# A change to a kernel

A Trainium2 kernel in raw Bass. Each change is traced through the code before it is run; then its result is given, and at the end why.

## The inputs

From the reference program:

~~~python
D_MODEL = 1024
BATCH = 1
SEQ = 1024
DEPTH = 1
DEC_BATCH = 8
DEC_SEQ = 4
PAST_LEN = 2048
PAGE_SIZE = 128
ATT_HEADS = 8
ATT_DH = 64
ATT_VD = 2 * ATT_DH
QK_WIDTH = ATT_HEADS * 2 * ATT_DH
ATT_WIDTH = ATT_HEADS * ATT_VD
ROPE_THETA = 10000.0
Q_BLOCK = 128
GM_GROUPS = 8
GM_CHUNK = 128
GM_WIDTH = 1024
GM_GC = GM_WIDTH // GM_GROUPS
SPLITS = (QK_WIDTH, 2 * QK_WIDTH, 2 * QK_WIDTH + ATT_WIDTH, 2 * QK_WIDTH + ATT_WIDTH + 2 * GM_WIDTH)
IN_WIDTH = SPLITS[-1] + 2 * D_MODEL
PEER_HEADS = 8
PEER_NKEYS = 128
PEER_EXPERTS = PEER_NKEYS * PEER_NKEYS
PEER_DKEY = 256
PEER_DHALF = PEER_DKEY // 2
PEER_TOPK = 16
PEER_TOK_BLOCK = 256
EPS = 1e-6
kernel_name = "hybrid_diffattn_gmlp_peer_step"
~~~

The reference program's inputs, by name, type and shape:

~~~text
x_prompt: float32 [1, 1024, 1024]
x_sample: float32 [8, 4, 1024]
cache_k: float32 [1, 160, 128, 8, 2, 64]
cache_v: float32 [1, 160, 128, 8, 128]
page_table: int32 [8, 16]
c_prompt: float32 [1, 1024]
c_sample: float32 [8, 1024]
w_ada: float32 [1, 1024, 6144]
b_ada: float32 [1, 6144]
norm1_g: float32 [1, 1024]
w_in: float32 [1, 1024, 7168]
q_norm_g: float32 [1, 64]
k_norm_g: float32 [1, 64]
lambda_q1: float32 [1, 64]
lambda_k1: float32 [1, 64]
lambda_q2: float32 [1, 64]
lambda_k2: float32 [1, 64]
subln_g: float32 [1, 128]
gm_v_norm_g: float32 [1, 128]
gm_ws: float32 [1, 8, 128, 128]
gm_bs: float32 [1, 8, 128]
w_att_out: float32 [1, 1024, 1024]
w_gm_out: float32 [1, 1024, 1024]
w_out: float32 [1, 1024, 1024]
norm2_g: float32 [1, 1024]
peer_w_q: float32 [1, 1024, 2048]
peer_subkeys: float32 [1, 8, 2, 128, 128]
peer_u: float32 [1, 16384, 1024]
peer_v: float32 [1, 16384, 1024]
~~~

## The kernel

This version passes the check below. Parts that the changes do not touch are left out, as marked.

~~~python
from contextlib import ExitStack
import concourse.bass as bass
from concourse import mybir
F32 = mybir.dt.float32
F32R = mybir.dt.float32r
U32 = mybir.dt.uint32
I32 = mybir.dt.int32
ALU = mybir.AluOpType
ACT = mybir.ActivationFunctionType
AX = mybir.AxisListType
P = 128
D = 1024
KD = D // P
NP = 1024
PT = NP // P
NSEQ, NDEC = 8, 4
NS = NSEQ * NDEC
NT = NP + NS
TILES = PT + 1
PAST, PAGE = 2048, 128
NPAGES = PAST // PAGE
H, DH, VD = 8, 64, 128
ZW = 7168
ZQ, ZK, ZV, ZU, ZGV, ZGA, ZGB = [D * n for n in range(7)]
CB = 512
# ... lines 26 to 29 left out
PH, NKEYS, TOPK = 8, 128, 16
SLOTS = PH * TOPK
# ... lines 32 to 43 left out
def front_phase(nc, g):
# ... lines 45 to 52 left out
    NM = CB // DH
    NG = CB // P
    BLOCKS = (4, 0, 5, 1, 10, 2, 8, 3, 11, 6, 9, 7, 12, 13)
    with ExitStack() as ctx:
        sb = lambda name, shape, dt=F32: ctx.enter_context(nc.sbuf_tensor(name, shape, dt))
# ... lines 58 to 71 left out
        ss = sb("z_sumsq", [P, NM])
# ... lines 73 to 76 left out
        vgain = sb("gate_v_gain", [P, P])
# ... lines 78 to 102 left out
        s_id, s_mp, s_sq, s_sqrt, s_rec, s_xn, s_h, s_ht, s_htc = [
# ... lines 104 to 129 left out
        NCONST = 16 * (2 * TILES + 3)
        with nc.Block() as block:
            @block.sync
            def _(sp):
# ... lines 134 to 144 left out
                def store(unit):
# ... lines 146 to 152 left out
                    if block in (2, 3, 4, 5):
                        keep = (g.o_kp, g.o_ks) if block < 4 else (g.o_vp, g.o_vs)
                        cols = slice(block % 2 * CB, (block % 2 + 1) * CB)
# ... lines 156 to 358 left out
            def _(dve):
# ... lines 360 to 363 left out
                for n in range(2):
                    nc.vector.tensor_tensor_reduce(lprod[:, n, :], lvec[:, 2 * n, :], lvec[:, 2 * n + 1, :], 1.0, 0.0,
                                                   ALU.mult, ALU.add, ldot[:, n:n + 1]).then_inc(s_ld, 1)
# ... lines 367 to 369 left out
                nc.vector.tensor_scalar(g.lam[:], ldif, LAMBDA_INIT, None, ALU.add).then_inc(s_lam, 1)
                dve.wait_ge(s_zero, 3)
                dve.wait_ge(s_gl, 64)
                def mod_rows(q):
# ... lines 374 to 379 left out
                    nc.vector.tensor_tensor(mod[:], ps_m[q], bias[:], ALU.add).then_inc(s_mod, 1)
                    if q != 1:
                        half = slice(64, 128) if q == 0 else slice(0, 64)
                        dve.wait_ge(s_mod, q + 1)
                        nc.vector.scalar_tensor_tensor(out=mod[half, :], in0=mod[half, :], scalar=1.0, in1=gain[half, :],
                                                       op0=ALU.add, op1=ALU.mult).then_inc(s_gain, 1)
                mod_rows(0)
                dve.wait_ge(s_mp, 32)
                def low_hT(t):
                    r = rows_of(t)
                    cols = slice(t * P, t * P + r)
                    dve.wait_ge(s_hth, t + 1)
                    nc.vector.tensor_tensor(hT[1][:, :, cols], ps_h[:].rearrange("p (k c) -> p k c", c=P)[:, :, 0:r],
                                            hT[0][:, :, cols].bitcast(F32), ALU.subtract).then_inc(s_htc, 1)
                for t in range(TILES):
                    r = rows_of(t)
                    m = modp if t < PT else mods
                    if t == PT:
                        dve.wait_ge(s_ms, 16 * 2 * NSEQ)
# ... lines 399 to 404 left out
                    nc.vector.tensor_tensor(h[0:r, t % 2, :], h[0:r, t % 2, :], m[0:r, 0, :], ALU.add).then_inc(s_h, 1)
# ... lines 406 to 408 left out
                dve.wait_ge(s_in, NCONST)
# ... lines 410 to 423 left out
                def step(kind, gain, t, j, raw, before):
# ... lines 425 to 432 left out
                    nc.vector.tensor_reduce(ss[0:r, 0:m], q3, AX.X, ALU.add).then_inc(s_ss, 1)
# ... lines 434 to 451 left out
                    dve.sem_inc(s_zo, 1)
# ... lines 453 to 458 left out
BANKS = 5
QB = 256
# ... lines 461 to 463 left out
def att_steps(p):
    return H * len(GROUPS_ATT[p]) + 7
# ... lines 466 to 472 stand in the diff
def spread(steps, others):
    out, n = [], 0
# ... lines 475 to 489 left out
def tail_phase(nc, g):
# ... lines 491 to 493 left out
    CH = 16
    QS = P // NS
    KS = SLOTS // QS
# ... lines 497 to 508 left out
    KP, VP = 4, 6
    SBANKS = 3
# ... lines 511 to 528 left out
    def units(kind, p, k):
# ... lines 530 to 554 left out
            if 25 <= k < 33:
                out += [("S", p, k - 25)]
        if kind == "satt":
            if k == 1:
                out += [("sq",)]
            if 0 <= k - 2 < 4 * NSEQ:
# ... lines 561 to 576 stand in the diff
    maxima, n = {}, 0
    for p in range(len(GROUPS_ATT)):
        for i in range(H * len(tiles_of(p))):
# ... lines 580 to 607 left out
    with ExitStack() as ctx:
        sb = lambda name, shape, dt=F32: ctx.enter_context(nc.sbuf_tensor(name, shape, dt))
        ident, mask, iota = sb("ident", [P, P]), sb("causal_mask", [P, P]), sb("iota16", [P, TOPK])
        hrow = sb("h2_rows", [P, 2, D])
# ... lines 612 to 614 left out
        top = sb("half_top", [P, HP, TOPK])
        topi, topf = sb("half_top_i", [P, HP, TOPK], U32), sb("half_top_f", [P, HP, TOPK])
        best, besti = sb("best", [P, PH, TOPK]), sb("best_i", [P, PH, TOPK], U32)
        part, partf = sb("best_part", [P, 2, SLOTS], U32), sb("best_part_f", [P, 2, SLOTS])
        key = sb("best_key", [P, 2, SLOTS])
        first, total, rec = sb("best_first", [P, PH]), sb("gate_sum", [P, PH]), sb("gate_rec", [P, PH])
# ... lines 621 to 627 stand in the diff
        a, ge, w = sb("a_now", [P, SLOTS]), sb("gelu_now", [P, SLOTS]), sb("w_now", [P, SLOTS])
        wcol = sb("w_columns", [P, P // 2 * 32 + 32])
        nmax, nbias, rsum = sb("neg_max", [P, 2, 2, 2]), sb("exp_bias", [P, 2, 2]), sb("row_sum", [P, 2, 2, 2])
        tot, rrec, coef = sb("row_total", [P, 4, 2]), sb("row_rec", [P, 4, 2]), sb("map2_coef", [P, 4])
        wsT, wsT_s = sb("wsT", [P, GROUPS, P]), sb("wsT_sample", [NS, GROUPS, NS])
        lower = rest[:, 0, :]
        gbias, gbias_s = sb("gate_bias", [P, GROUPS]), sb("gate_bias_sample", [NS, GROUPS])
        again = sb("subln_gain", [P, VD])
        vgain = sb("gate_v_gain_e", [P, P])
        hss, hsd, hrs = [sb(n, [P, 2, GROUPS]) for n in ("head_sumsq", "head_std", "head_rstd")]
# ... lines 638 to 643 stand in the diff
        def arena(*pieces):
            got = []
# ... lines 646 to 653 left out
        A, B, M, U, V, wr, kr, qTs, so = arena(
            ("turned_a", [P, KD, QB]), ("turned_b", [P, KD, QB]), ("mixed", [P, 2, D]), ("u_then_b", [P, 2, D]),
# ... lines 656 to 667 stand in the diff
        ps_t = ctx.enter_context(nc.psum_tensor("ps_turned", [P, CB], F32))
        ps_b = [ctx.enter_context(nc.psum_tensor(f"ps_bank{b}", [P, CB], F32))[:] for b in range(BANKS)]
        ps_b += [ps_y[:, 0:CB], ps_y[:, CB:D], ps_t[:]]
        s_full = [g.sem(f"bank{b}_filled") for b in range(BANKS + SBANKS)]
        s_taken = [g.sem(f"bank{b}_taken") for b in range(BANKS + SBANKS)]
# ... lines 673 to 683 left out
        s_w8 = [g.sem(f"m_weights{n}") for n in range(WR)]
        s_sst = [g.sem(f"m_scores_stored{n}") for n in range(2)]
# ... lines 686 to 693 stand in the diff
        s_in, s_zero, s_scl = [g.sem("f_" + n) for n in ("consts", "columns_zero", "scores_loaded")]
        s_h = [g.sem(f"f_h2_rows{n}") for n in range(2)]
# ... lines 696 to 702 left out
            g.sem("g_" + n) for n in ("dots", "gelu", "weights", "w_turned", "w_columns", "added", "gated", "y", "sample_w_turned")]
        s_x, s_st, s_g2 = [g.sem(n) for n in ("g_x2_loaded", "g_y_stored", "g_gate2_sample")]
# ... lines 705 to 711 stand in the diff
            eng.wait_ge(s_taken[place[unit][0]], place[unit][1] + 1)
        def bank(unit):
            return ps_b[place[unit][0]]
        def fills(ins, unit):
            ins.then_inc(s_full[place[unit][0]], 1)
        def takes(ins, unit):
            ins.then_inc(s_taken[place[unit][0]], 1)
        def open_bank(pe, unit):
            if place[unit][1] > 0:
                pe.wait_ge(s_taken[place[unit][0]], place[unit][1])
            return bank(unit)
        with nc.Block() as block:
            @block.sync
# ... lines 725 to 731 stand in the diff
                def qk_load(p, h):
                    n, tl = head_no(p, h), tiles_of(p)
# ... lines 734 to 779 left out
                def mix(m, k):
                    tl = PAIRS_MIX[m]
                    at = lambda a_, t, c=0: a_[t * P:t * P + rows(t), c:c + D]
                    if k == 0:
                        if m < PT // 2:
                            p = next(n for n, tiles in enumerate(GROUPS_ATT) if tl[0] in tiles)
                            for b in range(2):
                                sp.wait_ge(s_ast[b], 16 * (H // 2) * (p + 1))
                        else:
                            for b in range(2):
                                sp.wait_ge(s_sst2[b], 16 * H * NSEQ // 2)
# ... lines 791 to 817 left out
                    if k == 14:
# ... lines 819 to 822 left out
                        for dst, c in ((U[:, 0, :], 2), (U[:, 1, :], 3), (V[:, 0, :], 4)):
                            if m < PT // 2:
                                sp.dma_start(dst, g.mod[0:1, c * D:(c + 1) * D].broadcast_to([P, D])).then_inc(s_md, 16)
                            else:
                                for s in range(NSEQ):
                                    sp.dma_start(dst[s * NDEC:(s + 1) * NDEC],
                                                 g.mod[1 + s:2 + s, c * D:(c + 1) * D].broadcast_to([NDEC, D])).then_inc(s_md, 16)
# ... lines 830 to 839 left out
                    if 26 <= k < 34:
                        b = k - 26
                        taken(sp, ("S", m, b))
                        for i, t in enumerate(tl):
                            r = rows(t)
                            sp.dma_start(g.sc[t * P:t * P + r, b * QB:(b + 1) * QB], so[0:r, b % 2, i, :]).then_inc(s_sst[b % 2], 16)
                background = {"att": att, "mix": mix}
# ... lines 847 to 853 stand in the diff
                    sp.wait_ge(s_xst, 16 * 2 * min(2 * (f // 2 + 1), TILES))
                    if f < PT:
                        sp.dma_start(hrow[:, f % 2, :], g.h2[f * P:(f + 1) * P, :]).then_inc(s_h[f % 2], 16)
                    else:
                        for n in range(QS):
                            sp.dma_start(hrow[n * NS:(n + 1) * NS, f % 2, :], g.h2[NP:NT, :]).then_inc(s_h[f % 2], 16)
# ... lines 860 to 866 left out
                sp.dma_start(iota[:], g.iota16.broadcast_to([P, TOPK])).then_inc(s_in, 16)
                cols = slice(5 * D, 6 * D)
                sp.dma_start(g2[:], g.mod[0:1, cols].broadcast_to([P, D])).then_inc(s_in, 16)
# ... lines 870 to 881 left out
                def next_x2(d):
# ... lines 883 to 885 left out
                    if d + 1 == PT:
                        for j in range(GP4):
                            m = NS // GP4
                            sp.dma_start(xy[32 * j:32 * j + m, :], g.x2[NP + j * m:NP + (j + 1) * m, :]).then_inc(s_x, 16)
                            for n in range(2):
                                r = 32 * j + n * NDEC
                                sp.dma_start(g2[r:r + NDEC, :],
                                             g.mod[1 + 2 * j + n:2 + 2 * j + n, cols].broadcast_to([NDEC, D])).then_inc(s_g2, 16)
# ... lines 894 to 914 left out
            def _(pool):
# ... lines 916 to 925 left out
                def v_rows(t, i):
# ... lines 927 to 929 left out
                    other, slot, lap, used = v_place(n)
# ... lines 931 to 936 left out
                    pool.indirect_dma_start((vx if other else vr)[:, slot, :], None, g.peer_v,
                                            bass.IndirectOffsetOnAxis(ap=idxT[:, t % 3, k:k + 1], axis=0)).then_inc(
                                                (s_vx if other else s_vr)[slot], 16)
                nc.gpsimd.memset(eps[:], EPS).then_inc(s_eps, 1)
# ... lines 941 to 962 stand in the diff
                        pool.wait_ge(s_c, NCONST)
                        pool.dma_start(sqk, g.z[NP:NT, 0:2 * D].rearrange("t (n c) -> t n c", n=2)).then_inc(s_sq, 16)
                        new_values(0)
                        for n in range(KP):
# ... lines 967 to 971 left out
                    if 0 <= k - 3 < 4 * NSEQ:
                        for n in range(2 * (k - 3) + KP, 2 * (k - 3) + KP + 2):
                            if n < NSEQ * NPAGES // 2:
                                k_pair(n)
                    if 0 <= k - 10 < 4 * NSEQ:
                        for n in range(4 * (k - 10) + VP, 4 * (k - 10) + VP + 4):
                            if n < NSEQ * NPAGES:
# ... lines 979 to 994 stand in the diff
                    nu, nv = NU[t] if t <= PT else 0, NV[t - 1] if t else 0
                    for i in range(max(nu, nv)):
# ... lines 997 to 1001 left out
            def _(pe):
                pe.wait_ge(s_c, NCONST)
# ... lines 1004 to 1167 left out
                def satt(p, k):
                    if k == 1:
                        pe.wait_ge(s_sq, 16)
                        dst = open_bank(pe, ("sq",))
                        for n in range(2):
                            for h in range(H):
# ... lines 1174 to 1179 stand in the diff
                        if G % 4 == 0:
                            pe.wait_ge(s_qs, s + 1)
                        dst = open_bank(pe, ("ss", G))
# ... lines 1183 to 1197 stand in the diff
                                for j in range(4):
                                    h = 4 * hh + j
                                    last = nc.tensor.matmul(dst[32 * j:32 * (j + 1), 0:NDEC], qsel[:, s % 2, h, :],
                                                            qkT[:, 1, h, s * NDEC:(s + 1) * NDEC], start=hh == 0, stop=hh == 1)
                            fills(last, ("sn", s))
                    if k >= 8 and k % 4 == 0 and (k - 8) // 4 < NSEQ:
                        s = (k - 8) // 4
                        pe.wait_ge(s_sel, s + 1)
# ... lines 1206 to 1210 left out
                        dst = open_bank(pe, ("sb", s))
                        last = nc.tensor.matmul(dst[0:NDEC, 0:32], sprob[s % 2][:, PAST:PAST + NDEC], sel[:, s % 2, :], start=True, stop=True)
                        fills(last, ("sb", s))
                    y = k - 9
                    if 0 <= y < 4 * NSEQ:
                        s = y // 4
# ... lines 1217 to 1242 stand in the diff
                def turn_experts(f):
                    r = rows(f)
# ... lines 1245 to 1253 left out
                def add_rows(t, i):
                    m = NV[t] // GP4
                    four = [v_place(V0[t] + i + j) for j in range(GP4)]
                    for other, slot, lap, _ in four:
                        pe.wait_ge((s_vx if other else s_vr)[slot], 16 * lap)
                    if i == 0 and t > 0:
                        pe.wait_ge(s_gy, t)
                    if i % NS == 0:
                        pe.wait_ge(s_wc, WQ * t + i // NS + 1)
# ... lines 1263 to 1285 left out
            def _(act):
                act.wait_ge(s_eps, 1)
                def copy(dst, src, unit):
                    takes(nc.scalar.activation(dst, src, ACT.Copy), unit)
# ... lines 1290 to 1338 left out
                def early_mix(m, k):
# ... lines 1340 to 1355 left out
                    if k == 11:
                        for i, t in enumerate(tl):
                            act.wait_ge(s_hss, norm["a", t])
                            nc.scalar.activation(hsd[:, i, :], hss[:, i, :], ACT.Sqrt, bias=eps[:, :], scale=1.0 / VD).then_inc(s_hsd, 1)
# ... lines 1360 to 1365 left out
                def mix(m, k):
# ... lines 1367 to 1376 left out
                    if k == 2:
                        for i, t in enumerate(tl):
                            r = rows(t)
                            act.wait_ge(s_hss, norm["a", t])
                            nc.scalar.activation(hsd[0:r, i, :], hss[0:r, i, :], ACT.Sqrt, bias=eps[0:r, :], scale=1.0 / VD).then_inc(s_hsd, 1)
# ... lines 1382 to 1407 left out
                    if 25 <= k < 33:
                        b, r = k - 25, rows(tl[-1])
                        filled(act, ("S", m, b))
                        if b >= 2:
                            act.wait_ge(s_sst[b % 2], 16 * (4 * tl[0] + len(tl) * (b // 2)))
                        copy(so[0:r, b % 2, 0:len(tl), :], bank(("S", m, b)).rearrange("p (i n) -> p i n", i=2)[0:r, 0:len(tl), :], ("S", m, b))
                def satt(p, k):
                    if k == 1:
                        filled(act, ("sq",))
                        copy(spare[:, AT:AT + 2 * H * NS], bank(("sq",)), ("sq",))
                    G = k - 2
                    if 0 <= G < 4 * NSEQ:
                        s = G // 4
                        filled(act, ("ss", G))
                        if G % 4 == 0 and s >= 2:
                            filled(act, ("sb", s - 2))
                        copy(sprob[s % 2][:, (G % 4) * CB:(G % 4 + 1) * CB], bank(("ss", G)), ("ss", G))
                    if k >= 6 and (k - 6) % 4 == 0 and (k - 6) // 4 < NSEQ:
                        s = (k - 6) // 4
                        act.wait_ge(s_snb, s + 1)
                        nc.scalar.activation(sprob[s % 2][:], sprob[s % 2][:], ACT.Exp, bias=snb[:, s % 2:s % 2 + 1], scale=SCALE,
                                             accum_out=sse[:, s % 2:s % 2 + 1]).then_inc(s_se, 1)
                    if k >= 8 and k % 4 == 0 and (k - 8) // 4 < NSEQ:
# ... lines 1431 to 1437 stand in the diff
                background = {"att": att, "mix": mix, "satt": satt}
                for kind, p, k in FRONT:
                    background[kind](p, k)
                def gate_exp(f):
                    r = rows(f)
                    act.wait_ge(s_df, f + 1)
                    nc.scalar.activation(best[0:r], best[0:r], ACT.Exp).then_inc(s_ex, 1)
                def gelu(t, c):
                    cols = slice(c * CH, (c + 1) * CH)
                    act.wait_ge(s_u, U0[t] + (c + 1) * CH)
                    nc.scalar.activation(ge[:, cols], a[:, cols], ACT.Gelu).then_inc(s_ge, 1)
                def added(n):
                    return V0[n // WQ] + (n % WQ + 1) * NS
                def columns(t, part):
# ... lines 1452 to 1464 left out
                    else:
                        act.wait_ge(s_ws, 1)
                        nc.scalar.activation(dst, w_sT[:], ACT.Copy).then_inc(s_wc, 1)
# ... lines 1468 to 1485 left out
            def _(dve):
                a8, b8 = slice(0, 8), slice(8, 16)
                dve.wait_ge(s_c, NCONST)
                nc.vector.tensor_tensor(wsT[:], wsT[:], lower.unsqueeze(1).broadcast_to([P, GROUPS, P]), ALU.mult).then_inc(s_gm, 1)
# ... lines 1490 to 1494 left out
                nc.vector.memset(qsel[:], 0.0).then_inc(s_qz, 1)
# ... lines 1496 to 1511 left out
                def combine(p, n):
# ... lines 1513 to 1520 left out
                    else:
                        nc.vector.tensor_tensor(total_of, rsum[:, b, :, 0], rsum[:, b, :, 1], ALU.add).then_inc(s_tot, 1)
# ... lines 1523 to 1584 left out
                def gated(m, i, f):
# ... lines 1586 to 1591 left out
                    for c in range(HB):
                        grp = f * HB + c
                        cols = slice(grp * P, (grp + 1) * P)
# ... lines 1595 to 1597 left out
                def block_step(m, j, quarter):
# ... lines 1599 to 1602 left out
                    t, cols = tl[i], slice(b * QB, (b + 1) * QB)
                    r = rows(t)
                    src = bank(("W", m, j))[0:r, i * QB:(i + 1) * QB]
                    if quarter < 2:
# ... lines 1607 to 1619 left out
                        else:
                            dve.wait_ge(s_md, 48 * (m + 1) if m < PT // 2 else 48 * m + 48 * NSEQ)
# ... lines 1622 to 1624 left out
                    elif j >= 4:
                        taken(dve, ("W", m, j))
                        if j < 8:
                            taken(dve, ("W", m, j - 4))
                            nc.vector.tensor_tensor(M[0:r, i, cols], M[0:r, i, cols], U[0:r, i, cols], ALU.add).then_inc(s_m, 1)
                        else:
                            dve.wait_ge(s_xl, 16 * (tl[-1] + 1))
                            nc.vector.tensor_tensor(X[0:r, i, cols], X[0:r, i, cols], M[0:r, i, cols], ALU.add).then_inc(s_x2, 1)
# ... lines 1633 to 1640 left out
                def h2_shift(m, i):
# ... lines 1642 to 1644 left out
                    nc.vector.tensor_tensor(M[0:r, i, :], M[0:r, i, :], U[0:r, 1, :], ALU.add).then_inc(s_h2, 1)
# ... lines 1646 to 1680 left out
                def prepare(s):
# ... lines 1682 to 1686 left out
                    last.then_inc(s_qs, 1)
                def satt(p, k, quarter):
# ... lines 1689 to 1693 left out
                    if k >= 6 and (k - 6) % 4 == 0 and (k - 6) // 4 < NSEQ:
# ... lines 1695 to 1699 left out
                        if quarter == 1:
# ... lines 1701 to 1703 left out
                            nc.vector.tensor_reduce(sst[:, s % 2:s % 2 + 1], sprob[s % 2][:], AX.X, ALU.max, negate=True).then_inc(s_snm, 1)
                        if quarter == 2:
                            dve.wait_ge(s_snm, s + 1)
                            nc.vector.tensor_scalar(snb[:, s % 2:s % 2 + 1], sst[:, s % 2:s % 2 + 1], SCALE, None, ALU.mult).then_inc(s_snb, 1)
                    if k >= 7 and (k - 7) % 4 == 0 and (k - 7) // 4 < NSEQ and quarter == 2:
                        s = (k - 7) // 4
                        b = slice(s % 2, s % 2 + 1)
                        dve.wait_ge(s_se, s + 1)
# ... lines 1712 to 1728 stand in the diff
                        background[kind](p, k, quarter)
# ... lines 1730 to 1749 left out
                def candidates(f, half):
# ... lines 1751 to 1759 left out
                    nc.vector.tensor_tensor(cand[:, hs], both[:, hs, 0, :].unsqueeze(3).broadcast_to([r, n, TOPK, TOPK]),
                                            both[:, hs, 1, :].unsqueeze(2).broadcast_to([r, n, TOPK, TOPK]), ALU.add).then_inc(s_cand, 1)
# ... lines 1762 to 1790 left out
                def places(f, i):
                    r = rows(f)
                    bi = besti[0:r].rearrange("p h k -> p (h k)")
                    if i == 0:
                        nc.vector.tensor_scalar(part[0:r, 0, :], bi, 4, None, ALU.logical_shift_right).then_inc(s_part, 1)
                        nc.vector.tensor_scalar(part[0:r, 1, :], bi, TOPK - 1, None, ALU.bitwise_and).then_inc(s_part, 1)
# ... lines 1797 to 1799 left out
                def pick(f, i):
# ... lines 1801 to 1803 left out
                    hs, ss = slice(half * PH // 2, (half + 1) * PH // 2), slice(half * SLOTS // 2, (half + 1) * SLOTS // 2)
# ... lines 1805 to 1810 left out
                    if stage == 0:
                        if i == 0:
                            dve.wait_ge(s_pf, f + 1)
                        nc.vector.tensor_tensor(hot3[:, ss], partf[0:r, m, ss].unsqueeze(2).broadcast_to([r, SLOTS // 2, TOPK]),
                                                iota[0:r].unsqueeze(1).broadcast_to([r, SLOTS // 2, TOPK]), ALU.is_equal).then_inc(s_hot, 1)
# ... lines 1816 to 1819 left out
                    if stage == 2:
                        dve.wait_ge(s_pick, 2 * n + half + 1)
                        nc.vector.tensor_reduce(key[0:r, m, ss], got3[:, ss], AX.X, ALU.add).then_inc(s_key2, 1)
                def experts(f, i):
                    r = rows(f)
                    if i == 0:
# ... lines 1826 to 1828 left out
                        nc.vector.scalar_tensor_tensor(out=idxf[0:r, :], in0=key[0:r, 0, :], scalar=float(NKEYS), in1=key[0:r, 1, :],
                                                       op0=ALU.mult, op1=ALU.add).then_inc(s_idf, 1)
# ... lines 1831 to 1833 left out
                def gates(f, i):
                    r = rows(f)
                    if i == 0:
                        dve.wait_ge(s_ex, f + 1)
                        nc.vector.tensor_reduce(total[0:r, :], best[0:r], AX.X, ALU.add).then_inc(s_sum, 1)
# ... lines 1839 to 1876 left out
                def weights(t, c):
                    cols = slice(c * CH, (c + 1) * CH)
# ... lines 1879 to 1884 left out
                    nc.vector.tensor_tensor(w[:, cols], ge[:, cols], gt, ALU.mult).then_inc(s_w, 1)
                def result(t):
                    dve.wait_ge(s_v, V0[t + 1])
                    dve.wait_ge(s_x, 16 * (t + 1) + (16 * (GP4 - 1) if t == PT else 0))
                    if t == PT:
                        dve.wait_ge(s_g2, 16 * NSEQ)
                    nc.vector.tensor_tensor(yg[:], ps_y[:], g2[:], ALU.mult).then_inc(s_gy, 1)
                    dve.wait_ge(s_gy, t + 1)
                    nc.vector.tensor_tensor(xy[:], yg[:], xy[:], ALU.add).then_inc(s_y, 1)
                def pack_sample():
                    dve.wait_ge(s_idx, TILES)
                    dve.wait_ge(s_gate, TILES)
                    for n in range(QS):
                        nc.vector.tensor_copy(idx_s[n * NS:(n + 1) * NS, :], idx[0:NS, PT % 2, n * KS:(n + 1) * KS]).then_inc(s_pk, 1)
                        nc.vector.tensor_copy(gate_s[n * NS:(n + 1) * NS, :], gate[0:NS, PT % 2, n * KS:(n + 1) * KS]).then_inc(s_pk, 1)
# ... lines 1900 to 1924 left out
                nc.vector.transpose(w_sT[:], w[:, 0:KS]).then_inc(s_ws, 1)
                result(PT - 1)
                result(PT)
def build(nc, ins, outs):
    g = Shared()
    with ExitStack() as ctx:
        used = []
        def sem(name):
            used.append(nc.alloc_semaphore(name=name))
            return used[-1]
# ... lines 1935 to 1939 left out
        g.sem = sem
# ... lines 1941 to 1946 left out
        g.new_mask = ins["new_mask"]
# ... lines 1948 to 1953 left out
        g.gm_v_norm_g = ins["gm_v_norm_g"]
# ... lines 1955 to 1958 left out
        g.lower_T = ins["lower_T"]
        g.iota16 = ins["iota16"]
# ... lines 1961 to 1977 left out
        g.mod = nc.dram_tensor("scratch_mod", [1 + NSEQ, MODS * D], F32, kind="Internal").ap()
# ... lines 1979 to 1981 left out
        g.att = nc.dram_tensor("scratch_att", [NT, D], F32, kind="Internal").ap()
        g.x2 = nc.dram_tensor("scratch_x2", [NT, D], F32, kind="Internal").ap()
# ... lines 1984 to 1990 stand in the diff
        g.cache_kT = ins["cache_kT"]
        g.cache_vp = ins["cache_v"].rearrange("a n p h d -> (a n) p (h d)")
        run(front_phase)
        run(tail_phase)
_INS = ['x_prompt', 'x_sample', 'cache_v', 'page_table', 'c_prompt', 'c_sample', 'w_ada', 'b_ada', 'norm1_g',
        'w_in', 'q_norm_g', 'k_norm_g', 'lambda_q1', 'lambda_k1', 'lambda_q2', 'lambda_k2', 'subln_g', 'gm_v_norm_g',
# ... lines 1997 to 1999 left out
def _constants():
# ... lines 2001 to 2008 left out
    new_mask = np.tile(upper[0:NDEC, 0:NDEC], (P // NDEC, 1))
    row_select, map_sign = np.zeros((P, 32), f), np.zeros((P, 2), f)
    for j in range(4):
        for hh in range(2):
            for i in range(NDEC):
                for m in range(2):
                    row = 32 * j + 8 * hh + 4 * m + i
# ... lines 2016 to 2022 stand in the diff
    from concourse.bass_utils import run_bass_kernel_spmd as _run
    nc = _bacc.Bacc("TRN2", target_bir_lowering=False, num_devices=1)
# ... lines 2025 to 2041 left out
    cols = inputs["w_in"].reshape(KD, P, ZW // QB, QB).transpose(2, 1, 0, 3)
# ... lines 2043 to 2051 left out
~~~

## The check

Each version is built for the chip and then run in the instruction-level simulator with its race detector on. The run must end, and the outputs must be finite and agree with the reference within bounds. A version can fail by a data race, a semaphore race, a deadlock, NaN or inf, wrong values, a read of memory that it has not written, or a refusal by the build. The simulator fills memory that was never written with NaN and refuses most reads of bytes that still belong to an earlier tile.

## Change 1, to the kernel above

~~~diff
--- before.py
+++ after.py
@@ -466,7 +466,7 @@
 MIX_STEPS, EARLY_STEPS, EARLY = 35, 14, 16
 FUSED = (1, 2, 3)
 ESTEP = list(range(2, 18))
-SATT_STEPS = 4 * NSEQ + 12
+SATT_STEPS = 4 * NSEQ + 14
 def every(kind, p):
     n = {"att": lambda: att_steps(p), "mix": lambda: MIX_STEPS + (EARLY_STEPS if p in FUSED else 0), "satt": lambda: SATT_STEPS}[kind]()
     return [(kind, p, k) for k in range(n)]
@@ -557,20 +557,23 @@
         if kind == "satt":
             if k == 1:
                 out += [("sq",)]
+            if k >= 14 and (k - 14) % 4 == 0 and (k - 14) // 4 < NSEQ:
+                out += [("sr", (k - 14) // 4)]
             if 0 <= k - 2 < 4 * NSEQ:
                 out += [("ss", k - 2)] + ([("sn", (k - 2) // 4)] if (k - 2) % 4 == 3 else [])
             if k >= 8 and k % 4 == 0 and (k - 8) // 4 < NSEQ:
                 out += [("sa", (k - 8) // 4), ("sb", (k - 8) // 4)]
-            if 0 <= k - 9 < 4 * NSEQ:
-                out += [("so", k - 9)]
+            if 0 <= k - 9 < 4 * NSEQ and (k - 9) % 4 == 0:
+                out += [("so", (k - 9) // 4, f) for f in range(2)]
         return out
-    place, main, last_in = {}, 0, {}
+    place, main, other, last_in = {}, 0, 0, {}
     for step in FRONT + [step for steps, _, _ in BACK for step in steps]:
         for key in units(*step):
             if step[0] == "satt":
-                n = len(place) - main
-                place[key] = (BANKS + n % SBANKS, n // SBANKS)
-                last_in[n % SBANKS] = key
+                b = key[2] if key[0] == "so" else 2
+                place[key] = (BANKS + b, key[1] if key[0] == "so" else other)
+                other += key[0] != "so"
+                last_in[b] = key
             else:
                 place[key] = (main % BANKS, main // BANKS)
                 main += 1
@@ -621,7 +624,7 @@
         gate = sb("gates", [P, 2, SLOTS])
         idxf, idx = sb("experts_f", [P, SLOTS]), sb("experts", [P, 2, SLOTS], U32)
         idxT = sb("expertsT", [P, 3, P], U32)
-        idx_s, gate_s, w_sT = sb("experts_sample", [P, KS], U32), sb("gates_sample", [P, KS]), sb("w_sampleT", [P, NS])
+        idx_s, gate_s = sb("experts_sample", [P, KS], U32), sb("gates_sample", [P, KS])
         ur, vr = sb("u_rows", [P, RU, D]), sb("v_rows", [P, RV, D])
         xy, yg = sb("x2_then_y", [P, D]), sb("y_gated", [P, D])
         g2 = sb("gate2", [P, D])
@@ -638,6 +641,8 @@
         ms, rx, eps = sb("x2_square", [P, 2]), sb("x2_rstd", [P, 2]), sb("eps_e", [P, 1])
         ptab = sb("page_table_row", [1, NSEQ * NPAGES], I32)
         qsel = sb("q_by_rows", [P, 2, H, 32])
+        stack = sb("stacked_identities", [P, NS])
+        w_sT = stack
         rowsel, sgn, sel = sb("row_select", [P, 32]), sb("map_sign", [P, 3]), sb("row_weights", [P, 2, 32])
         nmask = sb("new_mask", [P, NDEC])
         sst, snb, sse, sco = sb("sample_neg_max", [P, 2]), sb("sample_bias", [P, 2]), sb("sample_sum", [P, 2]), sb("sample_coef", [P, 2])
@@ -656,12 +661,13 @@
             ("v_then_a", [P, 2, D]), ("weights", [P, WR, KD, QB]), ("subkeys", [P, KR, 2, NKEYS]),
             ("queryT", [P, 2, 2, QB]), ("scores_out", [P, 2, 2, QB]))
         skT = ur[:].rearrange("p n d -> p (n d)").rearrange("p (n e h c) -> p n e h c", n=KP, e=2, h=H)
+        skT_pages = ur[:].rearrange("p n d -> p (n d)").rearrange("p (n h c) -> p n h c", n=2 * KP, h=H)
         svr, spare = vr[:, 0:VP, :], vr[:, VP:RV, :].rearrange("p n d -> p (n d)")
         AT = 2 * (NPAGES + 1) * 32
         saT = spare[:, 0:AT].rearrange("p (b n c) -> p b n c", b=2, c=32)
         qkT = spare[:, AT:AT + 2 * H * NS].rearrange("p (n h t) -> p n h t", n=2, h=H)
         sprob, vnew = prob_sample, hrow[0:NDEC, 0, :]
-        sao = hrow[:, 1, 0:2 * QB].rearrange("p (b n) -> p b n", b=2)
+        sparts, sao = hrow[:, 1, :], yg[0:2 * NS, :].rearrange("p (b n) -> p b n", b=2)
         X = B[:].rearrange("p k c -> p (k c)").rearrange("p (i n) -> p i n", i=2)
         sqk = svr[0:NS, 0:2, :]
         ps_y = ctx.enter_context(nc.psum_tensor("ps_y", [P, D], F32))
@@ -686,8 +692,8 @@
         s_sqa, s_hss, s_hsd, s_hrs, s_an, s_a, s_m, s_x2, s_ms, s_sx, s_rx, s_hn, s_h2 = [g.sem("m_" + n) for n in (
             "att_square", "att_sumsq", "att_std", "att_rstd", "att_normed", "att_scaled", "mixed",
             "x2", "x2_square", "x2_std", "x2_rstd", "x2_normed", "h2")]
-        s_sq, s_vn, s_kp, s_qs, s_snm, s_snb, s_se, s_srs, s_sel = [g.sem("d_" + n) for n in (
-            "qk_loaded", "v_new", "first_pair_used", "q_by_rows", "neg_max", "exp_bias", "exp", "row_rec", "row_weights")]
+        s_sq, s_vn, s_vp, s_qs, s_snm, s_snb, s_se, s_srs, s_sel = [g.sem("d_" + n) for n in (
+            "qk_loaded", "v_new", "v_pages_used", "q_by_rows", "neg_max", "exp_bias", "exp", "row_rec", "row_weights")]
         s_sst2 = [g.sem(f"d_stored{n}") for n in range(2)]
         s_sk = [g.sem(f"d_k_pair{n}") for n in range(KP)]
         s_svp = [g.sem(f"d_v_page{n}") for n in range(VP)]
@@ -705,7 +711,7 @@
         s_ur = [g.sem(f"g_u_rows{j}") for j in range(RU)]
         s_vr = [g.sem(f"g_v_rows{j}") for j in range(RV)]
         s_vx = [g.sem(f"g_v_rows_extra{j}") for j in range(VE - RV)]
-        NCONST = 16 * 13
+        NCONST = 16 * 14
         def filled(eng, unit):
             eng.wait_ge(s_full[place[unit][0]], place[unit][1] + 1)
         def taken(eng, unit):
@@ -725,7 +731,7 @@
             def _(sp):
                 for dst, src in ((ident, g.ident), (mask, g.mask), (lower, g.lower_T), (again, g.subln_g.broadcast_to([P, VD])),
                                  (gbias, g.gm_bsT), (gbias_s, g.gm_bsT_s), (wsT, g.gm_wsT), (wsT_s, g.gm_wsT_s),
-                                 (rowsel, g.row_select), (nmask, g.new_mask), (vgain, g.gm_v_norm_g.broadcast_to([P, P]))):
+                                 (rowsel, g.row_select), (stack, g.stack), (nmask, g.new_mask), (vgain, g.gm_v_norm_g.broadcast_to([P, P]))):
                     sp.dma_start(dst if dst is lower else dst[:], src).then_inc(s_c, 16)
                 sp.dma_start(sgn[:, 0:2], g.map_sign).then_inc(s_c, 16)
                 sp.dma_start(ptab[:], g.page_table.rearrange("a b -> (a b)").unsqueeze(0)).then_inc(s_c, 16)
@@ -847,7 +853,7 @@
                 for kind, p, k in FRONT:
                     if kind != "satt":
                         background[kind](p, k)
-                filled(sp, ("so", 4 * NSEQ - 1))
+                filled(sp, ("sr", NSEQ - 1))
                 for b in range(2):
                     sp.wait_ge(s_sst2[b], 16 * H * NSEQ // 2)
                 def load_h2(f):
@@ -941,22 +947,19 @@
                 nc.gpsimd.memset(wcol[:], 0.0).then_inc(s_zero, 1)
                 def k_pair(n):
                     if n >= KP:
-                        if (n - KP) % 2 == 0:
-                            pool.wait_ge(s_kp, (n - KP) // 2 + 1)
-                        else:
-                            filled(pool, ("ss", (n - KP) // 2))
+                        filled(pool, ("ss", (n - KP) // 2))
                     for e in range(2):
                         page = pool.value_load(ptab[0:1, 2 * n + e:2 * n + e + 1], min_val=0, max_val=g.cache_kT.shape[0] - 1)
                         pool.dma_start(skT[:, n % KP, e],
                                      g.cache_kT[bass.ds(page, 1)].rearrange("a p h c -> (a p) h c")).then_inc(s_sk[n % KP], 16)
                 def v_page(n):
                     if n >= VP:
-                        filled(pool, ("so", (n - VP) // 4))
+                        pool.wait_ge(s_vp, (n - VP) // 4 + 1)
                     page = pool.value_load(ptab[0:1, n:n + 1], min_val=0, max_val=g.cache_vp.shape[0] - 1)
                     pool.dma_start(svr[:, n % VP, :], g.cache_vp[bass.ds(page, 1)].rearrange("a p c -> (a p) c")).then_inc(s_svp[n % VP], 16)
                 def new_values(s):
                     if s:
-                        filled(pool, ("so", 4 * s - 1))
+                        filled(pool, ("so", s - 1, 1))
                     pool.dma_start(vnew, g.z[NP + s * NDEC:NP + (s + 1) * NDEC, ZV:ZV + D]).then_inc(s_vn, 16)
                 def satt(k):
                     if k == 0:
@@ -979,16 +982,16 @@
                                 v_page(n)
                         if (k - 10) % 4 == 3 and (k - 10) // 4 + 1 < NSEQ:
                             new_values((k - 10) // 4 + 1)
-                    if k >= 14 and (k - 14) % 4 == 0 and (k - 14) // 4 < NSEQ:
-                        s = (k - 14) // 4
-                        taken(pool, ("so", 4 * s + 3))
+                    if k >= 16 and (k - 16) % 4 == 0 and (k - 16) // 4 < NSEQ:
+                        s = (k - 16) // 4
+                        taken(pool, ("sr", s))
                         for h in range(H):
-                            row = 32 * (h % 4) + h * NDEC
+                            row = NS * (h // 4) + h * NDEC
                             pool.dma_start(g.att[NP + s * NDEC:NP + (s + 1) * NDEC, h * VD:(h + 1) * VD],
-                                         sao[row:row + NDEC, s % 2, (h // 4) * VD:(h // 4 + 1) * VD]).then_inc(s_sst2[s % 2], 16)
+                                         sao[row:row + NDEC, s % 2, (h % 4) * VD:(h % 4 + 1) * VD]).then_inc(s_sst2[s % 2], 16)
                 for k in range(SATT_STEPS):
                     satt(k)
-                filled(pool, ("so", 4 * NSEQ - 1))
+                filled(pool, ("sr", NSEQ - 1))
                 for b in range(2):
                     pool.wait_ge(s_sst2[b], 16 * H * NSEQ // 2)
                 for t in range(TILES + 1):
@@ -1174,6 +1177,14 @@
                                 c = (n * H + h) * NS
                                 last = nc.tensor.transpose(dst[:, c:c + NS], sqk[:, n, h * P:(h + 1) * P], ident[0:NS, 0:NS])
                         fills(last, ("sq",))
+                    if k >= 14 and (k - 14) % 4 == 0 and (k - 14) // 4 < NSEQ:
+                        s = (k - 14) // 4
+                        for f in range(2):
+                            taken(pe, ("so", s, f))
+                        dst = open_bank(pe, ("sr", s))
+                        for f in range(2):
+                            last = nc.tensor.matmul(dst[NS * f:NS * (f + 1), :], stack[:], sparts[:, f * CB:(f + 1) * CB], start=True, stop=True)
+                        fills(last, ("sr", s))
                     G = k - 2
                     if 0 <= G < 4 * NSEQ:
                         s = G // 4
@@ -1183,15 +1194,13 @@
                         for e in range(2):
                             n = 2 * G + e
                             pe.wait_ge(s_sk[n % KP], 32 * (n // KP + 1))
-                            for hh in range(2):
-                                for j in range(4):
-                                    h = 4 * hh + j
-                                    last = nc.tensor.matmul(dst[32 * j:32 * (j + 1), e * QB:(e + 1) * QB], qsel[:, s % 2, h, :],
-                                                            skT[:, n % KP, :, h, :], start=hh == 0, stop=hh == 1)
-                            if e == 0:
-                                last.then_inc(s_kp, 1)
-                            else:
-                                fills(last, ("ss", G))
+                        four = skT_pages[:, 4 * G % (2 * KP):4 * G % (2 * KP) + 4]
+                        for hh in range(2):
+                            for j in range(4):
+                                h = 4 * hh + j
+                                last = nc.tensor.matmul(dst[32 * j:32 * (j + 1), :], qsel[:, s % 2, h, :], four[:, :, h, :],
+                                                        start=hh == 0, stop=hh == 1)
+                        fills(last, ("ss", G))
                         if G % 4 == 3:
                             dst = open_bank(pe, ("sn", s))
                             for hh in range(2):
@@ -1217,26 +1226,24 @@
                         if y % 4 == 0:
                             taken(pe, ("sa", s))
                             taken(pe, ("sb", s))
-                        dst = open_bank(pe, ("so", y))
-                        last_part = y % 4 == 3
-                        for hh in range(2):
-                            c = hh * VD
+                        for f in range(2):
+                            cols = slice(f * CB, (f + 1) * CB)
+                            dst = bank(("so", s, f))
+                            if y % 4 == 0:
+                                open_bank(pe, ("so", s, f))
                             for u in range(4):
                                 n = 4 * y + u
-                                if hh == 0:
+                                if f == 0:
                                     pe.wait_ge(s_svp[n % VP], 16 * (n // VP + 1))
-                                for j in range(4):
-                                    h = 4 * hh + j
-                                    last = nc.tensor.matmul(dst[32 * j:32 * (j + 1), c:c + VD], saT[:, s % 2, n % NPAGES, :],
-                                                            svr[:, n % VP, h * VD:(h + 1) * VD], start=u == 0, stop=u == 3 and not last_part)
-                            if last_part:
-                                if hh == 0:
+                                last = nc.tensor.matmul(dst[32 * u:32 * (u + 1), :], saT[:, s % 2, n % NPAGES, :], svr[:, n % VP, cols],
+                                                        start=y % 4 == 0, stop=y % 4 == 3 and u > 0)
+                            if f == 1:
+                                last.then_inc(s_vp, 1)
+                            if y % 4 == 3:
+                                if f == 0:
                                     pe.wait_ge(s_vn, 16 * (s + 1))
-                                for j in range(4):
-                                    h = 4 * hh + j
-                                    last = nc.tensor.matmul(dst[32 * j:32 * (j + 1), c:c + VD], saT[0:NDEC, s % 2, NPAGES, :],
-                                                            vnew[:, h * VD:(h + 1) * VD], start=False, stop=True)
-                        fills(last, ("so", y))
+                                fills(nc.tensor.matmul(dst[0:32, :], saT[0:NDEC, s % 2, NPAGES, :], vnew[:, cols], start=False, stop=True),
+                                      ("so", s, f))
                 background = {"att": att, "mix": mix, "satt": satt}
                 for kind, p, k in FRONT:
                     background[kind](p, k)
@@ -1415,6 +1422,12 @@
                     if k == 1:
                         filled(act, ("sq",))
                         copy(spare[:, AT:AT + 2 * H * NS], bank(("sq",)), ("sq",))
+                    if k >= 14 and (k - 14) % 4 == 0 and (k - 14) // 4 < NSEQ:
+                        s = (k - 14) // 4
+                        filled(act, ("sr", s))
+                        if s >= 2:
+                            act.wait_ge(s_sst2[s % 2], 16 * H * (s // 2))
+                        copy(sao[:, s % 2, :], bank(("sr", s))[0:2 * NS, :], ("sr", s))
                     G = k - 2
                     if 0 <= G < 4 * NSEQ:
                         s = G // 4
@@ -1431,7 +1444,7 @@
                         s = (k - 8) // 4
                         filled(act, ("sa", s))
                         if s >= 2:
-                            filled(act, ("so", 4 * (s - 2) + 3))
+                            filled(act, ("so", s - 2, 1))
                         copy(saT[:, s % 2, 0:NPAGES, :], bank(("sa", s)).rearrange("p (n c) -> p n c", c=32), ("sa", s))
                         filled(act, ("sb", s))
                         copy(saT[0:NDEC, s % 2, NPAGES, :], bank(("sb", s))[0:NDEC, 0:32], ("sb", s))
@@ -1712,17 +1725,14 @@
                         nc.vector.reciprocal(sco[:, b], sse[:, b]).then_inc(s_srs, 1)
                         dve.wait_ge(s_srs, s + 1)
                         nc.vector.tensor_scalar(sel[:, s % 2, :], rowsel[:], sco[:, b], sgn[:, 2:3], ALU.mult, ALU.mult).then_inc(s_sel, 1)
-                    y = k - 10
-                    if 0 <= y < 4 * NSEQ and quarter == 0:
-                        s = y // 4
-                        filled(dve, ("so", y))
-                        if y % 4 == 0:
-                            if s >= 2:
-                                dve.wait_ge(s_sst2[s % 2], 16 * H * (s // 2))
-                            takes(nc.vector.tensor_copy(sao[:, s % 2, :], bank(("so", y))[:, 0:QB]), ("so", y))
-                        else:
-                            taken(dve, ("so", y - 1))
-                            takes(nc.vector.tensor_tensor(sao[:, s % 2, :], sao[:, s % 2, :], bank(("so", y))[:, 0:QB], ALU.add), ("so", y))
+                    if k >= 13 and (k - 13) % 4 == 0 and (k - 13) // 4 < NSEQ and quarter == 0:
+                        s = (k - 13) // 4
+                        for f in range(2):
+                            filled(dve, ("so", s, f))
+                        if s:
+                            filled(dve, ("sr", s - 1))
+                        for f in range(2):
+                            takes(nc.vector.tensor_copy(sparts[:, f * CB:(f + 1) * CB], bank(("so", s, f))), ("so", s, f))
                 background = {"att": att, "mix": mix, "satt": satt}
                 for kind, p, k in FRONT:
                     for quarter in range(TICK):
@@ -1984,7 +1994,7 @@
         g.h2 = nc.dram_tensor("scratch_h2", [NT, D], F32, kind="Internal").ap()
         g.gm_wsT, g.gm_wsT_s = ins["gm_wsT"], ins["gm_wsT_s"]
         g.gm_bsT, g.gm_bsT_s = ins["gm_bsT"], ins["gm_bsT_s"]
-        g.row_select, g.map_sign = ins["row_select"], ins["map_sign"]
+        g.row_select, g.map_sign, g.stack = ins["row_select"], ins["map_sign"], ins["stacked_identities"]
         g.sc = nc.dram_tensor("scratch_scores", [NT, 2 * PH * NKEYS], F32, kind="Internal").ap()
         g.subkeysT = ins["peer_subkeysT"]
         g.lam = ctx.enter_context(nc.sbuf_tensor("lambda", [P, 1], F32))
@@ -2016,7 +2026,8 @@
                     row_select[row, (4 * hh + j) * NDEC + i] = 1.0
                     map_sign[row, 1 - m] = -1.0
     return {"ident": np.eye(P, dtype=f), "rope": np.ascontiguousarray(rope), "mask": upper, "new_mask": new_mask,
-            "lower_T": np.triu(np.ones((P, P), f)), "iota16": np.arange(TOPK, dtype=f)[None, :], "row_select": row_select, "map_sign": map_sign}
+            "lower_T": np.triu(np.ones((P, P), f)), "iota16": np.arange(TOPK, dtype=f)[None, :], "row_select": row_select, "map_sign": map_sign,
+            "stacked_identities": np.tile(np.eye(NS, dtype=f), (P // NS, 1))}
 def kernel(**inputs):
     import numpy as _np
     import concourse.bacc as _bacc
~~~

### Trace

1. Hunks in diff order.
 - `SATT_STEPS` goes from 44 to 46.
 - `units`: new `("sr", s)` at k = 14+4s; `("so", s, f)` only at k = 9+4s. `place`: `so` goes to bank 5+f at lap s, all other satt units to bank 7.
 - `w_sT` is now an alias of `stack` [128,32].
 - New view `skT_pages`; `sparts` = `hrow[:,1,:]`; `sao` moves to `yg[0:64]`.
 - `s_kp` is replaced by `s_vp`; NCONST becomes 14 constants with one more DMA.
 - SP and Pool end waits move to `sr` 7. Pool: `k_pair`, `v_page`, `new_values` and stores at k = 16+4s.
 - PE: `sr` matmuls, `ss` as 512-wide matmuls, `so` by page quadrant. ACT: `sr` copy. DVE: copies of `so` into `sparts`.
 - Host constant `stacked_identities`.

2. Constants. The loop holds ident, mask, lower, again, gbias, gbias_s, wsT, wsT_s, rowsel, stack, nmask, vgain = 12, plus sgn and ptab = 14. `NCONST = 16 * 14` agrees. `g.stack` reads `ins["stacked_identities"]`, and `_constants` returns that name as [128,32]. How `ins` is assembled is left out.

3. Space. `stack` takes the 128 bytes per partition that `w_sT` gave up. `sparts` and `sao` are views. No growth.

4. `ss` matmul. Page n, side e of `skT` is flat page 2n+e. For G=0 the slice is pages 0:4, for G=1 it is 4:8, for G=2 it is 0:4 again. Pairs 2G and 2G+1 have slots 0,1 or 2,3, so the pages match. `four[:, :, h, :]` is [128,4,128], 512 moving columns into one 2 KiB bank, which is the permitted maximum. `start=hh == 0` in each quadrant j clears its own bank × quadrant; hh=1 adds. Both pair waits now precede all matmuls.

5. Does reloading K pairs lose a wait with `s_kp` gone? `k_pair(n)` waits `filled(pool, ("ss", (n - KP) // 2))`. n=4 and n=5 wait for ss 0, which read pairs 0 and 1. The fill is on the last matmul, and matmuls complete in program order by the Trainium skill's TensorE page. The new wait covers both slots. Pool at step k asks for ss k-3, issued at PE step k-1: no cycle.

6. V pages. `v_page(6..9)` waits s_vp ≥ 1, `10..13` waits ≥ 2. The increment sits on the f=1, u=3 matmul of y, after every read of pages 4y..4y+3. y=1 needs pages 4..7, y=2 needs 8..11 (10, 11 requested after y=1), and the last y=31 needs 124..127, requested after y=30 at the latest. Each increment comes once per y, always from PE.

7. `so` accumulation. At y%4=0 each u starts quadrant u over the whole bank; y%4=1..3 add. Are the bits cleared mid-group? Starts touch different quadrants, or banks 5 and 6; `sr` and `ss` live in bank 7. At y%4=3, u=0 keeps the group open and the K=4 `vnew` matmul adds into rows 0:32 with `stop=True`. The PSUM page of the Trainium skill makes the zero region bank × written quadrants, so these groups are independent.

8. Values. The rows of `saT` columns are 4h+i; the bank holds those rows against heads 4f..4f+3. `stack` sums rows r, 32+r, 64+r, 96+r into `dst[32f:32f+32]`. For h=5, row = 32+20 = 52 and columns 128:256 of f=1: head 5. For h=0, row 0, columns 0:128. Correct.

9. Can bank 7, now shared by sq, ss, sn, sa, sb, sr with no rotation, deadlock?
 - k=5: PE fills ss 3, waits for ACT's copy in ACT step 5, fills sn 0.
 - k=6: PE opens ss 4 after sn 0 is taken. The DVE taking lines are left out; the printed branch for that sequence is `k >= 6 and (k - 6) % 4 == 0`.
 - k=8: ss 6, sa 0, sb 0; ACT copies in exactly that order.
 - k=14: PE waits `so` 0 taken (DVE step 13), then sn 2 taken, writes sr 0, then ss 12. ACT copies sr 0 before ss 12. `units` lists sr first, so laps agree.
 - k=42: only sr 7; its predecessor sr 6 was taken at 38.
 No printed wait points at a later step.

10. Banks 5 and 6. PE at k = 13 opens `so` for s=1 at lap 1, needing DVE's step 13 copy. DVE waits both `so` 0 fills from step 12. For s=1, DVE at 17 also waits sr 0 from step 14. Last: DVE at 41, PE sr 7 at 42. Ordered both ways, and `sparts` is fully written (128 rows, 1024 columns) before PE reads it.

11. Is `s_taken[7]` met by different increments, since ACT and DVE both raise it? Each next fill opens only after the preceding take, so the nth increment is fixed. No semaphore race there.

12. `sao` reuse. ACT for s=2 waits `s_sst2[0]` ≥ 128, the 8 stores of s=0 issued at Pool step 16; ACT is at step 22. Stores for s=2 wait on sr 2 taken, so no later store can fill that count. The last stores are at step 44, below 46; total 4·8·16 = 512 matches the final waits.

13. `yg` is later written by `result(0)`. Does anything order that after the stores' reads? Pool waits both `s_sst2` at 512 before its expert loop; those gathers feed PE's `add_rows`, which DVE awaits through `s_v`. The chain closes. Whether `yg` hosts part of the `arena` is in left-out lines.

14. `hrow` slots. `new_values(s)` waits `("so", s-1, 1)`, the last reader of `vnew`, f=0 being earlier in PE order. `load_h2` follows the fill of sr 7, which is after every `vnew` and `sparts` read. `saT` for s waits `("so", s-2, 1)`: both f are done.

15. `w_sT` overwrites `stack` by DVE's transpose near the end, long after sr 7; Pool waits for sr 7 before the gathers that DVE's earlier work depends on. `last_in` now names so(7,0), so(7,1) and sr 7 for banks 5, 6, 7, the true last users, though its readers are left out.

16. Operand rules: ACT and DVE copy from PSUM, Pool only moves SBUF by DMA, and PE outputs start at partitions 0, 32, 64 or 96. All legal.

17. Weighing: no printed line yields a fault. The riskiest new access is `sao` in `yg`, closed by Pool's `s_sst2` waits ahead of the gathers; next is the single bank 7, closed by the matching order of `units`, PE and ACT. What remains is left-out aliasing of `yg`. The forecast is a pass.

Verdict before the run: it passes the check (chance of passing: 85 in 100).

### Result

The version passed the check. It also gave the right result on a Trainium2 chip.

## Why change 1 passed

A near version deadlocked:

~~~text
DeadlockException: Deadlock detected!
simulate(): machine quiescent with 19 timeline(s) still parked — deadlock:
  Core 0: PE waits for ACT, ACT waits for PE.
  Core 0: PE is stuck at I-17925 (Matmult, kernel.py:1185): bank7_taken (Sem115) is 20 and must be >= 21. ACT I-26990 (Activation, kernel.py:1295) would add 1, but comes 1 instruction after I-26989, where ACT is stuck; 44 more instructions would add to it.
  Core 0: ACT is stuck at I-26989 (EventSemaphore, just before kernel.py:1295): bank7_filled (Sem107) is 20 and must be >= 21. PE I-17926
~~~

From that version to this one (the hunks that bear on the fault; 2 others are left out):

~~~diff
--- before.py
+++ after.py
@@ -558,4 +558,6 @@
             if k == 1:
                 out += [("sq",)]
+            if k >= 14 and (k - 14) % 4 == 0 and (k - 14) // 4 < NSEQ:
+                out += [("sr", (k - 14) // 4)]
             if 0 <= k - 2 < 4 * NSEQ:
                 out += [("ss", k - 2)] + ([("sn", (k - 2) // 4)] if (k - 2) % 4 == 3 else [])
@@ -564,6 +566,4 @@
             if 0 <= k - 9 < 4 * NSEQ and (k - 9) % 4 == 0:
                 out += [("so", (k - 9) // 4, f) for f in range(2)]
-            if k >= 14 and (k - 14) % 4 == 0 and (k - 14) // 4 < NSEQ:
-                out += [("sr", (k - 14) // 4)]
         return out
     place, main, other, last_in = {}, 0, 0, {}
@@ -1180,5 +1180,6 @@
                     if k >= 14 and (k - 14) % 4 == 0 and (k - 14) // 4 < NSEQ:
                         s = (k - 14) // 4
-                        pe.wait_ge(s_sp, s + 1)
+                        for f in range(2):
+                            taken(pe, ("so", s, f))
                         dst = open_bank(pe, ("sr", s))
                         for f in range(2):
@@ -1422,4 +1423,10 @@
                         filled(act, ("sq",))
                         copy(spare[:, AT:AT + 2 * H * NS], bank(("sq",)), ("sq",))
+                    if k >= 14 and (k - 14) % 4 == 0 and (k - 14) // 4 < NSEQ:
+                        s = (k - 14) // 4
+                        filled(act, ("sr", s))
+                        if s >= 2:
+                            act.wait_ge(s_sst2[s % 2], 16 * H * (s // 2))
+                        copy(sao[:, s % 2, :], bank(("sr", s))[0:2 * NS, :], ("sr", s))
                     G = k - 2
                     if 0 <= G < 4 * NSEQ:
@@ -1442,10 +1449,4 @@
                         filled(act, ("sb", s))
                         copy(saT[0:NDEC, s % 2, NPAGES, :], bank(("sb", s))[0:NDEC, 0:32], ("sb", s))
-                    if k >= 15 and (k - 15) % 4 == 0 and (k - 15) // 4 < NSEQ:
-                        s = (k - 15) // 4
-                        filled(act, ("sr", s))
-                        if s >= 2:
-                            act.wait_ge(s_sst2[s % 2], 16 * H * (s // 2))
-                        copy(sao[:, s % 2, :], bank(("sr", s))[0:2 * NS, :], ("sr", s))
                 background = {"att": att, "mix": mix, "satt": satt}
                 for kind, p, k in FRONT:
~~~

The weak point is bank 7, which now holds every `satt` unit except `so`. `open_bank` waits on a lap fixed by the order in `units`, so `units`, PE and ACT must agree on that order.

Before k = 14, bank 7 has 20 units: sq, ss 0 to 11, sn 0 to 2, and sa and sb for s = 0 and 1. This version lists `("sr", (k - 14) // 4)` ahead of `ss`. So sr 0 has lap 20 and needs `taken` at 20, and ss 12 has lap 21. PE issues `sr` first, and ACT copies `sr` first.

The near version listed `sr` after `ss`, while PE issued `sr` first. There sr 0 had lap 21. PE, at the Matmult I-17925, found `bank7_taken` at 20 and needed 21. The missing increment was ACT's copy of ss 12 (likely I-26990). ACT waited at I-26989 for `bank7_filled` to reach 21. The message names PE's I-17926 for that, the instruction right after the one where PE was stuck, so likely the second `sr` matmul, which carries the fill of `sr`; the fill of ss 12 comes later still.

Moving the ACT copy from step 15 to step 14 is also needed. With only `units` corrected, ss 12 would wait for sr 0's take, which ACT would reach only after its own wait for ss 12 (not run). The deciding rule comes from the code, in `place` and `open_bank`, and the message confirms it.

The trace in hindsight. Step 9 decided it: it found that PE, ACT and `units` all put sr 0 before ss 12, which is what the near version broke. It did not write out the lap values, which are 20 for sr 0 and 21 for ss 12. Steps 9, 13 and 15 touched left-out lines: DVE's taking of `sn`, the `arena` hosts and the readers of `last_in`. The pass settles those doubts for the simulator, and the right chip result shows no harm from them there.

To carry over. When units are moved onto one PSUM bank whose laps come from a listing, count the laps at the first step that holds the new unit, and check that the listing, the filling engine and the taking engine use the same order.
